# A change to a kernel

A Trainium2 kernel in Tile. Each change is traced through the code before it is run; then its result is given, and at the end why.

## The inputs

From the reference program:

~~~python
D_MODEL = 1024
BATCH = 1
SEQ = 512
DEPTH = 1
CHUNK = 64
N_LEFT_CHUNKS = 8
BAND = (N_LEFT_CHUNKS + 1) * CHUNK
ATT_HEADS = 8
ATT_HEAD_DIM = 64
D_ATT = ATT_HEADS * ATT_HEAD_DIM
D_CONV = D_MODEL // 2
CONV_WIDTH = 3
MAX_REL = 128
N_REL = 2 * MAX_REL + 1
EPS = 1e-6
NEG_BIG = -1e30
IN_SIZES = (D_ATT, D_ATT, D_ATT, D_ATT, D_CONV, D_CONV, D_CONV, D_CONV, D_MODEL, D_MODEL)
IN_COLS = sum(IN_SIZES)
IN_SPLITS = tuple(int(s) for s in np.cumsum(IN_SIZES)[:-1])
DEPTH_2 = 2
HEAD_DIM = 128
N_HEADS_A = 4
A_WIDTH = N_HEADS_A * HEAD_DIM
IDX_HEADS = 8
IDX_DIM = 64
IDX_TOPK_MAX = 256
N_HEADS_B = 4
GLA_DK = 64
GLA_DV = 128
GLA_GATE_RANK = 16
GLA_TAU = 16.0
B_WIDTH = N_HEADS_B * GLA_DV
N_HEADS_C = 8
C_WIDTH = N_HEADS_C * HEAD_DIM
SB_QBLOCK = 128
ROPE_THETA = 500000.0
ROPE_FRACTION = 4
D_FF = 4 * D_MODEL
N_EVEN = (DEPTH_2 + 1) // 2
N_ODD = DEPTH_2 // 2
AB_PROJ = sum(AB_SIZES)
_drawn_inputs = setup_inputs
def setup_inputs(seed=0):
    out = dict(first_inputs(seed))
    for name, value in second_inputs(seed + 1).items():
        if name != "x":
            out[name + "_2"] = value
    return out
def setup_inputs(seed=0):
    import zlib
    import numpy as np
    out = dict(_drawn_inputs(seed))
    spreads = {}
    factors = {'rel_bias': 4.642,
     'conv_b': 4.54,
     'gq_a_2': 8.0,
     'gk_a_2': 8.0,
     'b_gate_2': 2.978,
     'g_gla_2': 6.639,
     'gq_c_2': 8.0,
     'gk_c_2': 8.0}
    for name, (base, spread) in spreads.items():
        noise = np.random.default_rng([zlib.crc32(name.encode()), seed]).standard_normal(out[name].shape)
        drawn = base * np.exp(spread * noise) if base else spread * noise
        out[name] = __import__('jax').numpy.asarray(drawn.astype(out[name].dtype))
    for name, factor in factors.items():
        out[name] = (out[name] * factor).astype(out[name].dtype)
    return out
~~~

## The kernel

This version passes the check below. Parts that the changes do not touch are left out, as marked.

~~~python
from contextlib import ExitStack
import numpy as np
import concourse.bass as bass
import concourse.tile as tile
from concourse import mybir
from concourse.masks import make_identity
F32 = mybir.dt.float32
F32R = mybir.dt.float32r
U8 = mybir.dt.uint8
I32 = mybir.dt.int32
AF = mybir.ActivationFunctionType
ALU = mybir.AluOpType
AX = mybir.AxisListType
P = 128
T = 512
NT = T // P
D = 1024
KD = D // P
EPS = 1e-6
NEG = -1e30
RSQRT_MAGIC = float(0x5F3759DF)
# ... lines 22 to 43 stand in the diff
        def slot(name, dt=F32, tag="s"):
            return sp.tile([P, T], dt, tag=tag, bufs=SLOTS[tag], name=uid(name))
        def psum(name, tag="mm", shape=(P, T)):
            return pp.tile(list(shape), F32, tag=tag, bufs=BANKS[tag], name=uid(name))
        def tiny(name, n=16, tag="t16", bufs=24):
            return tp.tile([P, n], F32, tag=tag, bufs=bufs, name=uid(name))
        def first():
            return tc.high_priority(3000)
        def dump(name, tiles):
            if dbg is not None and name in dbg:
                for i, t_ in enumerate(tiles):
                    nc.sync.dma_start(dbg[name][i], t_)
        def heads(ap, n=4):
            return ap.rearrange("p (h d) -> p h d", h=n)
        xin = A["x"]
# ... lines 59 to 67 left out
        def col(name, i=0):
            o = CV[name][0] + i
            return vec[:, o:o + 1]
# ... lines 71 to 73 left out
        ident = cp.tile([P, P], F32, name="ident")
        make_identity(nc, ident)
        ones = cp.tile([P, 1], F32, name="ones")
        DVE.memset(ones, 1.0)
        ps = psum("warm", "acc")
# ... lines 79 to 87 left out
        DVE.tensor_tensor(gqk, col("gqc"), col("gkc"), op=ALU.mult)
# ... lines 89 to 101 left out
        def split(src, scale=None, tag="s", cols=slice(0, T)):
            hi = slot("hi", F32R, tag)
            lo = slot("lo", F32R, tag)
            if scale is None:
                ACT.activation(hi[:, cols], src[:, cols], AF.Copy)
                DVE.tensor_tensor(lo[:, cols], src[:, cols], hi[:, cols].bitcast(F32), op=ALU.subtract)
            else:
                ACT.activation(hi, src, AF.Copy, scale=scale)
                DVE.scalar_tensor_tensor(lo, src, scale, hi.bitcast(F32), op0=ALU.mult, op1=ALU.subtract)
            return hi, lo
        def scores(ps, q, k):
            PE.matmul(ps, q[0], k[0], start=True, stop=False)
            PE.matmul(ps, q[0], k[1], start=False, stop=False)
            PE.matmul(ps, q[1], k[0], start=False, stop=True)
        def split_w(raw, w, pieces=1):
            kd = raw.shape[1]
            hi = wp.tile([P, kd, w], F32R, tag="whi", bufs=3, name=uid("whi"))
            lo = wp.tile([P, kd, w], F32R, tag="wlo", bufs=3, name=uid("wlo"))
# ... lines 120 to 127 left out
            raw = wp.tile([P, kd, w], F32, tag="raw", bufs=2, name=uid("raw"))
# ... lines 129 to 135 left out
        def later(f):
            pending.append(f)
        def run_pending(last=None):
# ... lines 139 to 142 left out
            with first():
                if last is None:
                    for f in todo:
                        f()
                else:
                    with tc.issue_after(last.ins):
# ... lines 149 to 156 stand in the diff
                if ln[2] > 0:
                    continue
                with tc.issue_after(last.ins):
                    try:
                        n = next(ln[0])
                        ln[2] = ln[1] if n is None else n
                    except StopIteration:
                        lanes.remove(ln)
# ... lines 165 to 173 stand in the diff
                        lanes.remove(ln)
        def fm_tile(hi, lo, mt, xs, evac, i):
            kd = len(xs)
            ps = psum("fm")
            for k in range(kd):
                wh, wl = hi[:, k, mt:mt + P], lo[:, k, mt:mt + P]
                xh, xl = xs[k]
                PE.matmul(ps, wh, xh, start=k == 0, stop=False)
                PE.matmul(ps, wh, xl, start=False, stop=False)
                last = PE.matmul(ps, wl, xh, start=False, stop=k == kd - 1)
# ... lines 184 to 187 left out
        def proj_fm(W, r0, c0, ncols, xs, evac):
            kd = len(xs)
            w = 1024 // kd
            for ch in range(0, ncols, 2 * w):
                cw = min(2 * w, ncols - ch)
                raw = load_raw(kd, cw, (0, W[r0:r0 + kd * P, c0 + ch:c0 + ch + cw]))
                for hf in range(0, cw, w):
                    hi, lo = split_w(raw[:, :, hf:hf + w], w)
# ... lines 196 to 198 left out
        def proj_tok(W, r0, c0, xs, evac, tts=range(NT), pieces=1):
            kd = len(xs)
            pss = {tt: psum("tk") for tt in tts}
            for k0 in range(0, kd, 4):
                raw = load_raw(4, 512, (0, W[r0 + k0 * P:r0 + (k0 + 4) * P, c0:c0 + 512]), pieces=pieces)
                for k2 in range(0, 4, 2):
                    hi, lo = split_w(raw[:, k2:k2 + 2, :], 512, 2 if pieces > 1 and k0 + k2 == 0 else 1)
# ... lines 206 to 222 left out
        class SumSq:
# ... lines 224 to 226 left out
            def add(self, x, scale=1.0):
                if self.n == 0:
                    ACT.activation(self.acc, x, AF.Square, scale=scale)
                else:
                    sq = slot("sq", tag="sq")
# ... lines 232 to 240 left out
        def bcast(c4, name, tag="mm"):
# ... lines 242 to 244 left out
            t_ = slot(name)
# ... lines 246 to 252 left out
        def blk(t_, j):
            return t_[:, j * P:(j + 1) * P]
        def transpose_blocks(s, kmax, eng):
            ps = transposed([(kb, blk(s, kb)) for kb in range(kmax // P)])
            t_ = slot("pTs", tag="pTs")
# ... lines 258 to 265 left out
        def load_step(k):
            ps = transposed([(tt, blk(xblk[k], tt)) for tt in range(NT)], ("S0", "S1", "pT", "acc")[k % 4])
            t_ = "x" if k < 4 else "o"
            hi, lo = slot("hi", F32R, t_), slot("lo", F32R, t_)
# ... lines 270 to 274 left out
            with tc.issue_after(act.ins):
                if k == 0:
                    ACT.activation(sq0, xblk[k], AF.Square)
                else:
                    sq = slot("sq", tag="sq")
# ... lines 280 to 282 left out
        def norm_steps():
            for k in range(2, KD):
                load_x(k)
            for k in range(2, KD):
                with first():
                    load_step(k)
                yield
            s0 = tiny("s0", NT)
            DVE.reduce_sum(s0, heads(sq0), axis=AX.X)
            mean_rsqrt(r0, s0, NT, D)
            yield 16
            r0b = box["r0b"] = bcast(r0, "r0b", "acc")
            for k in range(KD):
                DVE.tensor_tensor(xf[k], xf[k], r0b, op=ALU.mult)
                xn[k] = split(xf[k], col("norm_g", k))
                yield 2
        W = A["w_in"]
        box = {}
        vtok = [None] * NT
# ... lines 302 to 314 stand in the diff
        gen = proj_tok(W, 0, 1024, xu, ev_v, pieces=4)
        with tc.issue_after(act[0].ins):
            next(gen)
        drain(gen)
        drain(proj_fm(W, 0, 0, 512, xu, ev_q))
        finish_lanes()
        drain(proj_fm(W, 0, 512, 512, xn, ev_k))
        with tc.issue_after(box["v"].ins):
            gab = cp.tile([P, 3 * P], F32, name="gab")
            nc.scalar.dma_start(gab, A["gab"])
            ropeA = cp.tile([P, NT, 2, 32], F32, name="ropeA")
# ... lines 326 to 337 stand in the diff
            bias = []
            for h2 in range(4):
                rv = slot("biasr", tag="g")
                for j in range(2):
                    h = 2 * h2 + j
                    nc.scalar.dma_start(rv[:, j * 256:(j + 1) * 256],
                                        bass.AP(tensor=rb.tensor, offset=rb.offset + h * NRB, ap=[[1, P], [1, 256]]))
                b = slot("bias", tag="go")
                DVE.tensor_copy(heads(b, 2), heads(rv, 2)[:, :, ::-1])
                for j in range(2):
                    DVE.memset(b[0:64, j * 256 + 192:(j + 1) * 256], NEG)
                    bias.append(b[:, j * 256:(j + 1) * 256])
        att = []
        def band_attention():
            units = [(tt, h) for tt in range(NT) for h in range(8)]
            st, pts, pa, sums = {}, {}, {}, {}
            for i in range(len(units) + 3):
                if i < len(units):
                    tt, h = units[i]
# ... lines 357 to 366 stand in the diff
                    DVE.tensor_tensor_reduce(out=s[:, kmax - near:kmax], in0=ps[:, kmax - near:kmax],
                                             in1=bias[h][:, 256 - near:], scale=1.0, scalar=-3e38,
                                             op0=ALU.add, op1=ALU.max, accum_out=m1)
                    nm = tiny("nm", 1)
                    if kmax > near:
                        m2 = tiny("m2", 1)
                        DVE.tensor_scalar(s[:, :kmax - near], ps[:, :kmax - near], col("rbc", h), -3e38,
# ... lines 374 to 377 left out
                    ACT.activation(s[:, :kmax], s[:, :kmax], AF.Exp, bias=nm, accum_out=sums[tt][:, h:h + 1])
                if 0 <= i - 2 < len(units):
                    pts[i - 2] = transpose_blocks(st.pop(i - 2), (units[i - 2][0] + 1) * P, ACT if i % 2 else DVE)
                if 0 <= i - 3:
                    tt, h = units[i - 3]
                    pT = pts.pop(i - 3)
                    if h == 0:
                        pa[tt] = psum("pa", "acc")
                    for kb in range(tt + 1):
                        PE.matmul(pa[tt][:, h * 64:(h + 1) * 64], blk(pT, kb), vtok[kb][:, h * 64:(h + 1) * 64],
                                  start=kb == 0, stop=kb == tt)
                    if h == 7:
                        rs = tp.tile([P, 8], F32, tag="sum8r", bufs=2, name=uid("rs"))
                        DVE.reciprocal(rs, sums[tt])
                        a = slot("att", tag="att")
                        DVE.tensor_tensor(heads(a, 8), heads(pa[tt], 8), rs[:, :, None].to_broadcast([P, 8, 64]),
                                          op=ALU.mult)
                        att.append(a)
                yield
        weave(band_attention(), 3, 2)
        gcs, vc = [None] * 4, [None] * 4
        def ev_gc(i, ps):
# ... lines 400 to 406 stand in the diff
            ACT.activation(a, cu[:, 2:], AF.Identity, scale=col("conv_w", 8 + i), bias=col("conv_b", i))
            DVE.scalar_tensor_tensor(a, cu[:, 1:T + 1], col("conv_w", 4 + i), a, op0=ALU.mult, op1=ALU.add)
            DVE.scalar_tensor_tensor(a, cu[:, 0:T], col("conv_w", i), a, op0=ALU.mult, op1=ALU.add)
            vc[i] = a
        def ev_gb(i, ps):
# ... lines 412 to 421 left out
        def ev_zc(i, ps):
            z = silu(ps)
            POOL.tensor_tensor(z, z, vc[i], op=ALU.mult)
# ... lines 425 to 438 left out
        for c in range(4):
# ... lines 440 to 450 left out
            drain(proj_fm(W, 0, 5120 + 256 * c, 256, xn, lambda i, ps, gv=gv: ev_ga(i, ps, gv, "isc")))
            drain(proj_fm(A["w_att_out"], 0, 256 * c, 256, atx, ev_ya))
            drain(proj_fm(A["w_conv_out"], 0, 256 * c, 256, cvx, ev_yc))
# ... lines 454 to 496 left out
        drain(proj_fm(A["w_out"], 0, 0, 1024, mx, ev_x1))
        W = A["w_in_ab"]
        ISQ = float(P) ** -0.5
        def rope(v, nh, tab, tt, half):
            vv = heads(v, nh)[:, :, 0:2 * half].rearrange("p h (a b) -> p h a b", a=2)
            cs = tab[:, tt, 0, :].rearrange("p (a b) -> p a b", a=2)[:, None, :, :].to_broadcast([P, nh, 2, half])
            sn = tab[:, tt, 1, :].rearrange("p (a b) -> p a b", a=2)[:, None, :, :].to_broadcast([P, nh, 2, half])
            t1 = tp.tile([P, nh, 2, half], F32, tag="rope", bufs=4, name=uid("rp"))
            t2 = tp.tile([P, nh, 2, half], F32, tag="rope", bufs=4, name=uid("rp"))
            POOL.tensor_tensor(t1, vv, cs, op=ALU.mult)
            POOL.tensor_tensor(t2, vv[:, :, ::-1, :], sn, op=ALU.mult)
            POOL.tensor_tensor(vv, t1, t2, op=ALU.add)
        def to_fm(tiles, tts, res, name, scale=1.0, tag="s", parts=False):
            lo, hi = min(tts) * P, (max(tts) + 1) * P
            for i in range(4):
                ps = transposed([(tt, blk(tiles[tt], i)) for tt in tts])
                if parts:
                    res[i] = split(ps, tag=tag, cols=slice(lo, hi))
                else:
                    res[i] = slot(name, tag=tag)
                    ACT.activation(res[i][:, lo:hi], ps[:, lo:hi], AF.Copy, scale=scale)
                yield
        iq, iqT = {}, [None] * 4
        def ev_iq(tt, ps):
            iq[tt] = slot("iq", tag="go")
# ... lines 522 to 528 stand in the diff
        smf = slot("smf", tag="isc")
        sm = slot("sm", tag="isc")
        smv = heads(sm)
        wab = cp.tile([P, NT, 8], F32, name="wab")
        wsg = cp.tile([P, NT, 8], F32, name="wsg")
        ik2 = slot("ik2", tag="isc")
        ikT = []
        def small1():
            ps = transposed([(tt, blk(smf, tt)) for tt in range(NT)])
            ACT.activation(sm, ps, AF.Copy)
            DVE.tensor_scalar(wsg, smv[:, :, 64:72], 0.0, 2.0, op0=ALU.is_ge, op1=ALU.mult)
            DVE.tensor_scalar(wsg, wsg, 1.0, None, op0=ALU.subtract)
            DVE.scalar_tensor_tensor(wab, smv[:, :, 64:72], 0.125 * 8.0 ** -0.5, wsg, op0=ALU.mult, op1=ALU.mult)
            for tt in range(NT):
                d = blk(ik2, tt)
                POOL.tensor_copy(d[:, 0:64], smv[:, tt, 0:64])
                rope(d[:, 0:64], 1, ropeI, tt, 8)
# ... lines 546 to 557 stand in the diff
                ACT.activation(ab, ab, AF.Ln, bias=1.0)
                mn = slot("mn", tag="g")
                DVE.tensor_scalar(mn, pg, col("b_gate", hp), 0.0, op0=ALU.add, op1=ALU.min)
                POOL.tensor_tensor(mn, mn, ab, op=ALU.subtract)
                b = slot("Bc")
                for tt in range(NT):
                    DVE.tensor_tensor_scan(blk(b, tt), ones.to_broadcast([P, P]), blk(mn, tt), 0.0, op0=ALU.mult, op1=ALU.add)
                Bc.append(b)
                yield
        def ev_small(i, ps):
            DVE.tensor_tensor(smf, ps, box["t0b"], op=ALU.mult)
            weave(small1(), 1, 4)
            weave(gates(), 3, 2)
        fm_tile(shi, slo, 0, nx, ev_small, 0)
        qb, kb_ = [None] * 2, [None] * 2
        def ev_qb(i, ps):
            qb[i] = slot("qb")
            DVE.scalar_tensor_tensor(qb[i], ps, 0.125, box["t0b"], op0=ALU.mult, op1=ALU.mult)
        def ev_kb(i, ps):
            kb_[i] = slot("kb")
            DVE.tensor_tensor(kb_[i], ps, box["t0b"], op=ALU.mult)
        drain(proj_fm(W, 0, 2120, 256, nx, ev_qb))
        drain(proj_fm(W, 0, 2376, 256, nx, ev_kb))
        n0 = cp.tile([P, P], F32, name="negm0")
        POOL.memset(n0, 0.0)
        POOL.memset(n0[0:64, 64:128], NEG)
        negm = [n0]
        SIDE = ("S0", "S1", "acc")
        def index_scores():
            n = 0
            for tt in (1, 2, 3):
                kmax = (tt + 1) * P
# ... lines 590 to 600 stand in the diff
                        DVE.tensor_scalar(acc[:, :kmax], rl[:, :kmax], wsg[:, tt, h:h + 1], None, op0=ALU.mult)
                    else:
                        DVE.scalar_tensor_tensor(acc[:, :kmax], rl[:, :kmax], wsg[:, tt, h:h + 1], acc[:, :kmax],
                                                 op0=ALU.mult, op1=ALU.add)
# ... lines 605 to 611 stand in the diff
                while len(negm) <= tt + (tt < 3):
                    yield
                acc = negm[tt]
                for r_ in range(16):
                    m8 = tp.tile([P, 8], F32, tag="m8", bufs=4, name=uid("m8"))
                    DVE.max(out=m8, in_=acc[:, :kmax])
                    DVE.match_replace(out=acc[:, :kmax], in_to_replace=m8, in_values=acc[:, :kmax], imm_value=-3e38)
                    yield
                DVE.tensor_scalar(acc[:, :kmax], acc[:, :kmax], -2e38, NEG, op0=ALU.is_gt, op1=ALU.mult)
        def tok_copy(scale, name, tag="s"):
            res = [None] * NT
            def ev(tt, ps):
# ... lines 624 to 630 stand in the diff
                raw_[tt] = slot(name, tag="go")
                ACT.activation(raw_[tt], ps, AF.Copy, scale=T0[:, tt:tt + 1])
                sq = slot("sq", tag="sq")
                ACT.activation(sq, raw_[tt], AF.Square)
                DVE.reduce_sum(ssq[:, tt, :], heads(sq), axis=AX.X)
                if tt < NT - 1:
                    return
                rs_ = cp.tile([P, NT * 4], F32, name=name + "_rs")
                mean_rsqrt(rs_, ssq.rearrange("p t h -> p (t h)"), NT * 4, P)
# ... lines 640 to 670 stand in the diff
            def upper(ap):
                return ap.rearrange("p b (g a m) -> p b g a m", a=2, m=m)[:, :, :, 1, :]
            bv = v4(Bc[hp])
            dl = slot("dl", tag="g")
            dv = v4(dl)
            ref = bv[:, :, 0, m - 1:m]
            POOL.tensor_tensor(dv, bv, ref[:, :, :, None].to_broadcast([P, T // (2 * m), 2, m]), op=ALU.subtract)
            ACT.activation(dv[:, :, 1, :], dv[:, :, 1, :], AF.Exp, scale=1.0 / 16)
            ACT.activation(dv[:, :, 0, :], dv[:, :, 0, :], AF.Exp, scale=-1.0 / 16)
            POOL.tensor_tensor(dv[:, :, 0, :], dv[:, :, 0, :], v4(kb_[hp])[:, :, 0, :], op=ALU.mult)
            for j in range(2):
                r = slice(j * 64, (j + 1) * 64)
                (DVE if j else POOL).tensor_tensor(yz[r, :, j, :].rearrange("p b (g m) -> p b g m", m=m), upper(heads(dl)[r]),
                                   upper(heads(qb[hp])[r]), op=ALU.mult)
            yield
            ps = gram_bank()
            pv = ps.rearrange("p b (j t) -> p b j t", j=2)
            for b in range(NT):
                PE.matmul(ps[:, b, :], blk(dl, b), yz[:, b, :, :], start=True, stop=True)
# ... lines 690 to 696 stand in the diff
                    for o in range(0, P, 2 * m):
                        ACT.activation(g_[o:o + m, :, o + m:o + 2 * m], pv[o:o + m, :, j, o // 2:o // 2 + m], AF.Copy)
        def grams():
            yzs = []
            for i in range(2):
                t_ = slot("yz", tag="pTs")
                POOL.memset(t_, 0.0)
                yzs.append(t_.rearrange("p (b j t) -> p b j t", b=NT, j=2))
            todo = [level(hp, li, m, yzs[hp]) for li, m in enumerate((1, 2, 4, 8, 16, 32, 64)) for hp in range(2)]
            for i in range(2):
                next(todo[i])
            for hp in range(2):
                yield from diagonal(hp)
            for i, lv in enumerate(todo):
                drain(lv)
                if i + 2 < len(todo):
# ... lines 713 to 729 stand in the diff
                bl = heads(Bc[hp])
                tot = bl[:, :, P - 1:P]
                et = tp.tile([P, NT, 1], F32, tag="et", bufs=2, name=uid("et"))
                ACT.activation(et, tot, AF.Exp, scale=1.0 / 16)
                ets.append(et)
                ke = slot("ke", tag="g")
                kev = heads(ke)
                POOL.tensor_tensor(kev, tot.to_broadcast([P, NT, P]), bl, op=ALU.subtract)
                ACT.activation(ke, ke, AF.Exp, scale=1.0 / 16)
                POOL.tensor_tensor(ke, ke, kb_[hp], op=ALU.mult)
                yield 8
                ps = transposed([(b, blk(ke, b)) for b in range(NT - 1)])
                kt = slot("keT", tag="go")
                ACT.activation(kt[:, 0:3 * P], ps[:, 0:3 * P], AF.Copy)
                kes.append(kt)
                yield
# ... lines 746 to 763 left out
        def attend():
            units = [(h, tt) for h in range(4) for tt in range(NT)]
            st, pts, po = {}, {}, {}
            for i in range(len(units) + 3):
                if i < len(units):
                    h, tt = units[i]
                    kmax = (tt + 1) * P
                    ps = psum("S", f"S{i % 2}")
                    PE.matmul(ps[:, :kmax], blk(qaT[h], tt), kaT[h][:, :kmax], start=True, stop=True)
                    s = st[i] = slot("S", tag="Ss")
                    m1 = tiny("m1", 1)
                    DVE.tensor_tensor_reduce(out=s[:, :kmax], in0=ps[:, :kmax], in1=negm[tt][:, :kmax], scale=1.0,
                                             scalar=-3e38, op0=ALU.add, op1=ALU.max, accum_out=m1)
                    nm = tiny("nm", 1)
                    DVE.tensor_scalar(nm, m1, -1.0, None, op0=ALU.mult)
                    sm_ = tiny("sum", 1)
                    ACT.activation(s[:, :kmax], s[:, :kmax], AF.Exp, bias=nm, accum_out=sm_)
                    rc = tiny("rc", 1)
                    DVE.reciprocal(rc, sm_)
                    DVE.tensor_scalar(s[:, :kmax], s[:, :kmax], rc, None, op0=ALU.mult)
                if 0 <= i - 2 < len(units):
                    pts[i - 2] = transpose_blocks(st.pop(i - 2), (units[i - 2][1] + 1) * P, ACT)
                if 0 <= i - 3:
                    h, tt = units[i - 3]
                    pT = pts.pop(i - 3)
                    if tt == 0:
                        po[h] = psum("oa", "acc")
                    for kb in range(tt + 1):
                        PE.matmul(blk(po[h], tt), blk(va[kb], h), blk(pT, kb), start=kb == 0, stop=kb == tt)
                    if tt == NT - 1:
                        oax.append(split(po[h], tag="o"))
                yield
        weave(decayed(), 1, 2)
        vb, ev = tok_copy(T0, "vb")
# ... lines 798 to 805 stand in the diff
        def ev_og(tt, ps):
            a = slot("og", tag="g")
            ACT.activation(a, ps, AF.Copy, scale=T0[:, tt:tt + 1])
            g_ = slot("ogs")
            ACT.activation(g_, a, AF.Sigmoid)
            POOL.tensor_tensor(g_, g_, a, op=ALU.mult)
            POOL.tensor_tensor(heads(g_), heads(g_), gab[:, None, 2 * P:3 * P].to_broadcast([P, 4, P]), op=ALU.mult)
            gs[tt] = g_
        drain(proj_tok(W, 0, 3160, nx, ev_og))
        finish_lanes()
        dump("oa", [x_[0].bitcast(F32) for x_ in oax])
        obx = []
        def decay_out():
            pos, ob = [], []
            so, ro = tiny("so", 16), tiny("ro", 16)
            for tt in range(NT):
                po = psum("ob", ("S0", "S1", "acc", "pT")[tt])
                pos.append(po)
                for hp in range(2):
                    if tt:
                        PE.matmul(po[:, 2 * hp * P:(2 * hp + 2) * P], blk(qes[hp], tt), states[hp][tt], start=True,
                                  stop=False)
                    for h in (2 * hp, 2 * hp + 1):
                        PE.matmul(blk(po, h), gatt[h][:, tt, :], blk(vb[tt], h), start=tt == 0,
                                  stop=tt == 0 or h % 2 == 1)
                sq = slot("sq", tag="sq")
                ACT.activation(sq, po, AF.Square)
                DVE.reduce_sum(so[:, tt * 4:(tt + 1) * 4], heads(sq), axis=AX.X)
                yield
            mean_rsqrt(ro, so, 16, P)
            for tt in (3, 0, 1, 2):
                o_ = slot("ob")
                for h in range(4):
                    DVE.scalar_tensor_tensor(blk(o_, h), blk(pos[tt], h), ro[:, tt * 4 + h:tt * 4 + h + 1],
                                             blk(gs[tt], h), op0=ALU.mult, op1=ALU.mult)
# ... lines 841 to 847 stand in the diff
        def residual(x, ss, gname, nxt, done):
            def ev(i, ps):
                DVE.tensor_tensor(x[i], ps, x[i], op=ALU.add)
                nxt[i] = split(x[i], col(gname, i))
                ss.add(x[i])
# ... lines 853 to 859 left out
        def scale_of(ss, dst, after=None):
# ... lines 861 to 873 left out
        drain(proj_fm(A["w_out_ab"], 0, 0, 1024, oax, add_to(x)))
        ss3 = SumSq()
        drain(proj_fm(A["w_out_ab"], 512, 0, 1024, obx, residual(x, ss3, "gn0", nx3, scale_of(ss3, T3, mk_bcast(T3, "t3b")))))
# ... lines 877 to 894 left out
        for g in range(4):
# ... lines 896 to 898 left out
            drain(proj_fm(A["w_down0"], g * 1024, 0, 1024, hid,
# ... lines 900 to 902 left out
        W = A["w_in_c"]
# ... lines 904 to 911 left out
        def c_side(grp, c0, is_q):
            nm_ = "cq" if is_q else "ck"
            raw_, res = [None] * NT, [None] * 4
            ssq = cp.tile([P, NT, 4], F32, name=uid(nm_ + "ss"))
            rr = []
            def ev(tt, ps):
                raw_[tt] = slot(nm_, tag="go")
                ACT.activation(raw_[tt], ps, AF.Copy)
                sq = slot("sq", tag="sq")
# ... lines 921 to 930 left out
            drain(proj_tok(W, 0, c0, nx4, ev))
            return res, rr
        def stick_breaking(cq, ck, vcv, rq):
            rn = cp.tile([P, NT, 4], F32, name=uid("rn"))
# ... lines 935 to 937 left out
            for i in range(len(units) + 3):
                if i < len(units):
                    h, tt = units[i]
                    kmax = (tt + 1) * P
                    ps = psum("S", f"S{i % 2}")
                    PE.matmul(ps[:, :kmax], blk(cq[h], tt), ck[h][:, :kmax], start=True, stop=True)
                    sg = st[i] = slot("sgp", tag="Ss")
                    sn = slot("sgn", tag="isc")
                    ACT.activation(sn[:, :kmax], ps[:, :kmax], AF.Sigmoid, scale=rn[:, tt, h:h + 1])
                    ACT.activation(sg[:, :kmax], ps[:, :kmax], AF.Sigmoid, scale=rq[:, tt, h:h + 1])
                    dg = slice(kmax - P, kmax)
                    POOL.affine_select(out=sn[:, dg], in_=sn[:, dg], pattern=[[-1, P]], compare_op=ALU.is_gt, fill=1.0,
# ... lines 950 to 956 stand in the diff
                    DVE.tensor_tensor(sg[:, :kmax], sg[:, :kmax], R[:, 1:kmax + 1], op=ALU.mult)
                if 0 <= i - 2 < len(units):
                    ats[i - 2] = transpose_blocks(st.pop(i - 2), (units[i - 2][1] + 1) * P, ACT if i % 2 else DVE)
                if 0 <= i - 3:
                    h, tt = units[i - 3]
                    aT = ats.pop(i - 3)
                    if tt == 0:
                        po[h] = psum("oc", "acc")
                    for kb in range(tt + 1):
                        PE.matmul(blk(po[h], tt), blk(vcv[kb], h), blk(aT, kb), start=kb == 0, stop=kb == tt)
                    if tt == NT - 1:
                        ocx.append(split(po[h], tag="o" if len(ocx) < 4 else "s"))
                yield (3 if i < 3 else None)
        def c_group(grp):
            vcv, ev = tok_copy(T4, "vcv", "s" if grp else "att")
            ck, _ = c_side(grp, 1024 + 512 * grp, False)
            cq, rq = c_side(grp, 512 * grp, True)
            gen = proj_tok(W, 0, 2048 + 512 * grp, nx4, ev)
# ... lines 975 to 978 left out
            drain(gen)
# ... lines 980 to 983 left out
        drain(proj_fm(A["w_out_c"], 0, 0, 1024, ocx[:4], add_to(x)))
        drain(proj_fm(A["w_out_c"], 512, 0, 1024, ocx[4:6], add_to(x)))
        finish_lanes()
        ss5 = SumSq()
        drain(proj_fm(A["w_out_c"], 768, 0, 1024, ocx[6:],
# ... lines 989 to 991 left out
        for g in range(4):
            hid = mlp_up(A["w_up1"], g, nx5, "t5b")
            if g == 0:
                for tt in range(NT):
                    row = []
                    for hf in range(2):
                        ps = transposed([(j, blk(x[hf * 4 + j], tt)) for j in range(4)])
                        t_ = slot("xo", tag="go" if hf else "att")
                        ACT.activation(t_, ps, AF.Copy)
                        row.append(t_)
                    xo.append(row)
            for hf in range(2):
# ... lines 1004 to 1007 left out
                drain(proj_tok(A["w_down1"], g * 1024, hf * 512, hid, ev_o))
def host_arrays(inp):
    a = {n: np.ascontiguousarray(np.asarray(v)) for n, v in inp.items()}
    A = {"x": a["x"][0], "w_in": a["w_in"][0], "w_att_out": a["w_att_out"][0], "w_conv_out": a["w_conv_out"][0],
         "w_out": a["w_out"][0], "w_in_ab": a["w_in_ab_2"][0], "w_gate_up": a["w_gate_up_2"][0],
         "w_out_ab": a["w_out_ab_2"][0], "w_in_c": a["w_in_c_2"][0], "w_out_c": a["w_out_c_2"][0],
         "w_up0": a["w_up_2"][0], "w_up1": a["w_up_2"][1], "w_down0": a["w_down_2"][0], "w_down1": a["w_down_2"][1]}
    def c(v):
        return np.asarray(v).reshape(-1, P).T
# ... lines 1017 to 1022 stand in the diff
    rel = np.clip(np.arange(383) - 127, -128, 128) + 128
    A["rb_ext"] = a["rel_bias"][0][:, rel]
    pos = np.arange(T, dtype=np.float32)
    def rope(rot):
        half = rot // 2
        inv = np.power(np.float32(500000.0), -np.arange(half, dtype=np.float32) * np.float32(2.0) / np.float32(rot))
        ang = (pos[:, None] * inv[None, :].astype(np.float32)).astype(np.float32)
        cs, sn = np.cos(ang), np.sin(ang)
        r = np.stack([np.concatenate([cs, cs], 1), np.concatenate([-sn, sn], 1)], 1)
        return r.reshape(NT, P, 2, rot).transpose(1, 0, 2, 3).astype(np.float32)
# ... lines 1033 to 1039 stand in the diff
    return {n: np.ascontiguousarray(v) for n, v in A.items()}
def kernel(**inputs):
# ... lines 1042 to 1048 stand in the diff
    with tile.TileContext(nc) as tc:
        body(tc, A, out)
    r = run_bass_kernel_spmd(nc, [{f"in_{n}": a for n, a in arrays.items()}], core_ids=[0])
    return r.results[0]["out_0"].reshape(1, T, D)
~~~

## The check

Each version is built for the chip and then run in the instruction-level simulator with its race detector on. The run must end, and the outputs must be finite and agree with the reference within bounds. A version can fail by a data race, a semaphore race, a deadlock, NaN or inf, wrong values, a read of memory that it has not written, or a refusal by the build. The simulator fills memory that was never written with NaN and refuses most reads of bytes that still belong to an earlier tile. Tile gives a tile its slot at its first write; tiles of one tag take their slots in the order in which the code first writes them, while other ready work may be reordered; a deadlock over slots is found when the kernel is built.

## Change 1, to the kernel above

~~~diff
--- before.py
+++ after.py
@@ -22,22 +22,27 @@
 CV = {}
 _o = 0
 for _n, _w in (("norm_g", 8), ("gf", 8), ("gm0", 8), ("gm1", 8), ("gn0", 8), ("gn1", 8),
-               ("conv_w", 12), ("conv_b", 4), ("b_gate", 2), ("gqc", 1), ("gkc", 1), ("rbc", 8)):
+               ("conv_w", 12), ("conv_b", 4), ("b_gate", 2), ("gqc", 1), ("gkc", 1), ("rbc", 8), ("gqr", 1),
+               ("gkr", 1)):
     CV[_n] = (_o, _w)
     _o += _w
 NCV = _o
-SLOTS = {"s": 35, "x": 8, "o": 8, "att": 4, "isc": 3, "go": 6, "Ss": 4, "pTs": 2, "g": 4, "sq": 2}
+SLOTS = {"s": 39, "x": 8, "o": 8, "att": 4, "isc": 3, "go": 6, "Ss": 4, "pTs": 2, "g": 4, "sq": 2}
+FILL = 480
 BANKS = {"mm": 4, "S0": 1, "S1": 1, "pT": 1, "acc": 1}
 def body(tc, A, out, dbg=None):
     nc = tc.nc
     ACT, DVE, PE, POOL = nc.scalar, nc.vector, nc.tensor, nc.gpsimd
     with ExitStack() as es:
+        fp = es.enter_context(tc.tile_pool(name="fill", bufs=1))
+        wp = es.enter_context(tc.tile_pool(name="w", bufs=1))
+        sp = es.enter_context(tc.tile_pool(name="slots", bufs=1))
         cp = es.enter_context(tc.tile_pool(name="const", bufs=1))
-        sp = es.enter_context(tc.tile_pool(name="slots", bufs=1))
         tp = es.enter_context(tc.tile_pool(name="tiny", bufs=1))
-        wp = es.enter_context(tc.tile_pool(name="w", bufs=1))
         pp = es.enter_context(tc.tile_pool(name="ps", bufs=1, space=bass.MemoryType.PSUM))
         cnt = [0]
+        fill = fp.tile([P, FILL], F32, name="fill")
+        nc.gpsimd.memset(fill[:, 0:1], 0.0)
         def uid(s):
             cnt[0] += 1
             return f"{s}_{cnt[0]}"
@@ -149,8 +154,8 @@
                         for f in todo:
                             f()
         lanes = []
-        def weave(gen, every=1, delay=1):
-            lanes.append([gen, every, delay])
+        def weave(gen, every=1, delay=1, name=""):
+            lanes.append([gen, every, delay, name])
         def tick(last):
             for ln in lanes[:]:
                 ln[2] -= 1
@@ -165,9 +170,12 @@
         def drain(gen):
             for _ in gen:
                 pass
-        def finish_lanes():
-            while lanes:
-                for ln in lanes[:]:
+        def finish_lanes(name=None):
+            while True:
+                left = [ln for ln in lanes if name in (None, ln[3])]
+                if not left:
+                    return
+                for ln in left:
                     try:
                         next(ln[0])
                     except StopIteration:
@@ -302,13 +310,18 @@
         def ev_v(tt, ps):
             vtok[tt] = slot("vtok")
             box["v"] = ACT.activation(vtok[tt], ps, AF.Copy, scale=r0[:, tt:tt + 1])
-        qT, kT = [None] * 4, [None] * 4
+        qT, kz = [None] * 4, [None] * 8
+        def pad_rows(t_, j):
+            POOL.memset(t_[64 - 64 * j:128 - 64 * j, :], 0.0)
         def ev_q(i, ps):
             qT[i] = slot("qT")
             DVE.scalar_tensor_tensor(qT[i], ps, 0.125, box["r0b"], op0=ALU.mult, op1=ALU.mult)
         def ev_k(i, ps):
-            kT[i] = slot("kT")
-            ACT.activation(kT[i], ps, AF.Copy)
+            for j in range(2):
+                t_ = kz[2 * i + j] = slot("kz")
+                r = slice(64 * j, 64 * j + 64)
+                pad_rows(t_, j)
+                ACT.activation(t_[r, :], ps[r, :], AF.Copy)
         with first():
             act = [load_step(0), load_step(1)]
         weave(norm_steps(), 3, 2)
@@ -326,12 +339,13 @@
             nc.scalar.dma_start(ropeA, A["ropeA"])
             ropeI = cp.tile([P, NT, 2, 16], F32, name="ropeI")
             nc.scalar.dma_start(ropeI, A["ropeI"])
-            gmask = cp.tile([P, 6, P], U8, name="gmask")
-            for i in range(2):
+            gmask = cp.tile([P, 5, P], U8, name="gmask")
+            for i, n_ in ((0, 3), (3, 2)):
                 gmf = slot("gmf", tag="g")
-                nc.scalar.dma_start(gmf[:, 0:3 * P], A["gmask"][:, 3 * i:3 * i + 3, :])
-                POOL.tensor_copy(gmask[:, 3 * i:3 * i + 3, :], gmf[:, 0:3 * P].rearrange("p (m s) -> p m s", m=3))
+                nc.scalar.dma_start(gmf[:, 0:n_ * P], A["gmask"][:, i:i + n_, :])
+                POOL.tensor_copy(gmask[:, i:i + n_, :], gmf[:, 0:n_ * P].rearrange("p (m s) -> p m s", m=n_))
             wgu = cp.tile([P, 256], F32, name="wgu")
+            POOL.memset(wgu, 0.0)
             nc.scalar.dma_start(wgu[96:112, :], A["w_gate_up"])
             rb = A["rb_ext"]
             NRB = rb.shape[1]
@@ -357,10 +371,8 @@
                     kmax = (tt + 1) * P
                     if h == 0:
                         sums[tt] = tp.tile([P, 8], F32, tag="sum8", bufs=2, name=uid("sums"))
-                    hp, hh = h // 2, (h % 2) * 64
                     ps = psum("S", f"S{h % 2}")
-                    PE.matmul(ps[:, :kmax], blk(qT[hp], tt)[hh:hh + 64, :], kT[hp][hh:hh + 64, :kmax],
-                              start=True, stop=True)
+                    PE.matmul(ps[:, :kmax], blk(qT[h // 2], tt), kz[h][:, :kmax], start=True, stop=True)
                     near = min(kmax, 256)
                     s = st[i] = slot("S", tag="Ss")
                     m1 = tiny("m1", 1)
@@ -400,7 +412,7 @@
             gcs[i] = slot("gc")
             ACT.activation(gcs[i], ps, AF.Copy)
         def ev_u(i, ps):
-            cu = sp.tile([P, T + 2], F32, tag="R", bufs=2, name=uid("cu"))
+            cu = tp.tile([P, T + 2], F32, tag="R", bufs=2, name=uid("cu"))
             DVE.memset(cu[:, 0:2], 0.0)
             DVE.tensor_tensor(cu[:, 2:], ps, gcs[i], op=ALU.mult)
             a = gcs[i]
@@ -522,7 +534,7 @@
             ACT.activation(iq[tt], ps, AF.Copy, scale=T0[:, tt:tt + 1])
             rope(iq[tt], 8, ropeI, tt, 8)
             if tt == NT - 1:
-                weave(to_fm(iq, (1, 2, 3), iqT, "iqT", tag="o", parts=True), 2, 6)
+                weave(to_fm(iq, (1, 2, 3), iqT, "iqT", tag="o", parts=True), 2, 12)
         drain(proj_tok(W, 0, 1536, nx, ev_iq, tts=(1, 2, 3)))
         raw = load_raw(KD, P, (0, W[:, 2048:2176]), (96, W[:, 3144:3160]))
         shi, slo = split_w(raw, P)
@@ -546,12 +558,19 @@
                 POOL.tensor_copy(d[:, 64:128], d[:, 0:64])
             yield 17
             ps = transposed([(tt, blk(ik2, tt)) for tt in range(NT)])
-            ikT.extend(split(ps))
+            for j in range(2):
+                hi, lo = slot("hi", F32R), slot("lo", F32R)
+                r = slice(64 * j, 64 * j + 64)
+                pad_rows(hi.bitcast(F32), j)
+                pad_rows(lo.bitcast(F32), j)
+                ACT.activation(hi[r, :], ps[r, :], AF.Copy)
+                DVE.tensor_tensor(lo[r, :], ps[r, :], hi[r, :].bitcast(F32), op=ALU.subtract)
+                ikT.append((hi, lo))
         Bc = []
         def gates():
             for hp in range(2):
                 pg = psum("pg", "S1")
-                PE.matmul(pg, blk(wgu, hp)[96:112, :], smf[96:112, :], start=True, stop=True)
+                PE.matmul(pg, blk(wgu, hp), smf, start=True, stop=True)
                 ab = slot("ab", tag="g")
                 ACT.activation(ab, pg, AF.Abs, bias=col("b_gate", hp))
                 ACT.activation(ab, ab, AF.Exp, scale=-1.0)
@@ -590,11 +609,9 @@
                 acc = slot("isc", tag="isc")
                 negm.append(acc)
                 for h in range(8):
-                    hp, hh = h // 2, (h % 2) * 64
                     ps = psum("is", SIDE[n % 3])
                     n += 1
-                    scores(ps[:, :kmax], [blk(q_, tt)[hh:hh + 64, :] for q_ in iqT[hp]],
-                           [k_[hh:hh + 64, :kmax] for k_ in ikT])
+                    scores(ps[:, :kmax], [blk(q_, tt) for q_ in iqT[h // 2]], [k_[:, :kmax] for k_ in ikT[h % 2]])
                     rl = slot("rl", tag="Ss")
                     ACT.activation(rl[:, :kmax], ps[:, :kmax], AF.Relu, scale=wab[:, tt, h:h + 1])
                     if h == 0:
@@ -605,7 +622,7 @@
                     yield
                 POOL.memset(acc[0:64, kmax - 64:kmax], -1e38)
                 if tt == 1:
-                    weave(best_keys(), 2, 2)
+                    weave(best_keys(), 2, 2, "keys")
         def best_keys():
             for tt in (1, 2, 3):
                 kmax = (tt + 1) * P
@@ -624,7 +641,15 @@
                 res[tt] = slot(name, tag=tag)
                 ACT.activation(res[tt], ps, AF.Copy, scale=scale[:, tt:tt + 1])
             return res, ev
-        def qk_side(c0, gofs, post, name):
+        def gained(gofs, name):
+            t_ = cp.tile([P, NT, 2, 32], F32, name=name)
+            g_ = gab[:, gofs:gofs + 32]
+            POOL.tensor_tensor(t_[:, :, 0, :], ropeA[:, :, 0, :], g_[:, None, :].to_broadcast([P, NT, 32]), op=ALU.mult)
+            for j in range(2):
+                POOL.tensor_tensor(t_[:, :, 1, 16 * j:16 * j + 16], ropeA[:, :, 1, 16 * j:16 * j + 16],
+                                   g_[:, None, 16 - 16 * j:32 - 16 * j].to_broadcast([P, NT, 16]), op=ALU.mult)
+            return t_
+        def qk_side(c0, tab, gcol, post, name):
             raw_, res = [None] * NT, [None] * NT
             ssq = cp.tile([P, NT, 4], F32, name=name + "_ss")
             def ev(tt, ps):
@@ -640,31 +665,34 @@
                 if post != 1.0:
                     DVE.tensor_scalar(rs_, rs_, post, None, op0=ALU.mult)
                 for t2 in range(NT):
-                    for h in range(4):
-                        v = blk(raw_[t2], h)
-                        DVE.scalar_tensor_tensor(v, v, rs_[:, t2 * 4 + h:t2 * 4 + h + 1], gab[:, gofs:gofs + P],
-                                                 op0=ALU.mult, op1=ALU.mult)
-                    rope(raw_[t2], 4, ropeA, t2, 16)
-                weave(to_fm(raw_, range(NT), res, name + "T"), 3, 24)
+                    v = heads(raw_[t2])
+                    DVE.tensor_tensor(v, v, rs_[:, t2 * 4:t2 * 4 + 4, None].to_broadcast([P, 4, P]), op=ALU.mult)
+                    rope(raw_[t2], 4, tab, t2, 16)
+                weave(to_fm(raw_, range(NT), res, name + "T", gcol), 3, 24, "qk")
             drain(proj_tok(W, 0, c0, nx, ev))
             return res
-        gatt = []
-        for h in range(4):
-            g_ = slot("gatt", tag="att")
-            POOL.memset(g_, 0.0)
-            gatt.append(heads(g_))
+        gatt = [heads(slot("gatt", tag="att")) for _ in range(4)]
+        hsel = cp.tile([P, 2], F32, name="hsel")
+        POOL.memset(hsel, 0.0)
+        POOL.memset(hsel[0:64, 0:1], 1.0)
+        POOL.memset(hsel[64:128, 1:2], 1.0)
         ngr = [0]
         def gram_bank():
             ngr[0] += 1
-            return psum("gr", SIDE[ngr[0] % 3], (P, NT, P))
+            return psum("gr", SIDE[ngr[0] % 2], (P, NT, P))
         def diagonal(hp):
+            own = slot("own", tag="g")
+            POOL.tensor_tensor(own, kb_[hp], qb[hp], op=ALU.mult)
+            yield
+            ps = gram_bank()
+            for b in range(NT):
+                PE.matmul(ps[:, b, 0:2], blk(own, b), hsel, start=True, stop=True)
+            dsb = tp.tile([P, NT, 2], F32, tag="dsb", bufs=2, name=uid("dsb"))
+            DVE.tensor_copy(dsb, ps[:, :, 0:2])
             for j in range(2):
-                ps = gram_bank()
                 for b in range(NT):
-                    PE.matmul(ps[:, b, :], blk(kb_[hp], b)[j * 64:(j + 1) * 64, :], blk(qb[hp], b)[j * 64:(j + 1) * 64, :],
-                              start=True, stop=True)
-                DVE.copy_predicated(gatt[2 * hp + j], gmask[:, 0, :][:, None, :].to_broadcast([P, NT, P]), ps)
-                yield
+                    ACT.activation(gatt[2 * hp + j][:, b, :], ident, AF.Copy, scale=dsb[:, b, j:j + 1])
+            yield
         def level(hp, li, m, yz):
             def v4(t_):
                 return t_.rearrange("p (g a m) -> p g a m", a=2, m=m)
@@ -690,7 +718,7 @@
             for j in range(2):
                 g_ = gatt[2 * hp + j]
                 if m <= 16:
-                    msk = upper(gmask[:, li + 1:li + 2, :])
+                    msk = upper(gmask[:, li:li + 1, :])
                     DVE.copy_predicated(upper(g_), msk.to_broadcast([P, NT, 64 // m, m]),
                                         pv[:, :, j, :].rearrange("p b (g m) -> p b g m", m=m))
                 else:
@@ -713,17 +741,16 @@
                     next(todo[i + 2])
                 yield
         weave(index_scores(), 1, 9)
-        weave(grams(), 5, 18)
-        kaT = qk_side(512, P, 1.0, "ka")
-        qaT = qk_side(0, 0, ISQ, "qa")
+        kaT = qk_side(512, gained(P, "ropeK"), col("gkr"), 1.0, "ka")
+        qaT = qk_side(0, gained(0, "ropeQ"), col("gqr"), ISQ, "qa")
+        weave(grams(), 5, 3, "grams")
         va, ev = tok_copy(T0, "va")
         drain(proj_tok(W, 0, 1024, nx, ev))
-        finish_lanes()
         qes, kes, states = [], [], [[None] * NT for _ in range(2)]
         ets = []
         def decayed():
             for hp in range(2):
-                qe = slot("qe", tag="g")
+                qe = slot("qe")
                 ACT.activation(qe, Bc[hp], AF.Exp, scale=1.0 / 16)
                 POOL.tensor_tensor(qe, qe, qb[hp], op=ALU.mult)
                 qes.append(qe)
@@ -798,8 +825,9 @@
         gen = proj_tok(W, 0, 2632, nx, ev)
         for _ in range(3):
             next(gen)
-        finish_lanes()
-        weave(attend(), 3, 1)
+        finish_lanes("keys")
+        finish_lanes("qk")
+        weave(attend(), 2, 1)
         drain(gen)
         weave(sum_states(), 4, 2)
         gs = [None] * NT
@@ -841,7 +869,7 @@
                 ob.append(o_)
             ob = ob[1:] + ob[:1]
             dump("ob", ob)
-            yield 16
+            yield 19
             for i in range(4):
                 obx.append(split(transposed([(tt, blk(ob[tt], i)) for tt in range(NT)])))
                 yield 2
@@ -950,7 +978,7 @@
                                        base=0, channel_multiplier=1)
                     POOL.affine_select(out=sg[:, dg], in_=sg[:, dg], pattern=[[-1, P]], compare_op=ALU.is_gt, fill=0.0,
                                        base=0, channel_multiplier=1)
-                    R = sp.tile([P, T + 2], F32, tag="R", bufs=2, name=uid("R"))
+                    R = tp.tile([P, T + 2], F32, tag="R", bufs=2, name=uid("R"))
                     POOL.memset(R[:, kmax:kmax + 1], 1.0)
                     DVE.tensor_tensor_scan(R[:, 0:kmax][:, ::-1], sn[:, :kmax][:, ::-1], zero.to_broadcast([P, kmax]), 1.0,
                                            op0=ALU.mult, op1=ALU.add)
@@ -1017,6 +1045,8 @@
     parts = [c(a["norm_g"][0]), c(a["final_norm_g"]), c(a["g_mix_2"][0]), c(a["g_mix_2"][1]), c(a["g_ffn_2"][0]),
              c(a["g_ffn_2"][1]), c(a["conv_w"][0]), c(a["conv_b"][0]), c(a["b_gate_2"][0]), c(a["gq_c_2"][0]),
              c(a["gk_c_2"][0]), np.broadcast_to(a["rel_bias"][0][:, 256][None, :], (P, 8))]
+    for n_ in ("gq_a_2", "gk_a_2"):
+        parts.append(np.concatenate([np.ones(32, np.float32), a[n_][0][32:]])[:, None])
     A["vec"] = np.concatenate(parts, axis=1)
     rows = np.concatenate([a["gq_a_2"][0], a["gk_a_2"][0], a["g_gla_2"][0]])
     A["gab"] = np.broadcast_to(rows[None, :], (P, 3 * P))
@@ -1033,7 +1063,7 @@
     A["ropeA"] = rope(32)
     A["ropeI"] = rope(16)
     s, t = np.arange(P)[:, None], np.arange(P)[None, :]
-    ms = [s == t]
+    ms = []
     for m in (1, 2, 4, 8, 16):
         ms.append((s // (2 * m) == t // (2 * m)) & (s % (2 * m) < m) & (t % (2 * m) >= m))
     A["gmask"] = np.stack(ms, 1).astype(np.float32)
@@ -1042,7 +1072,7 @@
     import concourse.bacc as bacc
     from concourse.bass_utils import run_bass_kernel_spmd
     arrays = host_arrays(inputs)
-    nc = bacc.Bacc("TRN2", target_bir_lowering=False, num_devices=1)
+    nc = bacc.Bacc("TRN2", target_bir_lowering=False, num_devices=1, dynamic_dma_scratch_size=2048)
     A = {n: nc.dram_tensor(f"in_{n}", a.shape, mybir.dt.from_np(a.dtype), kind="ExternalInput").ap()
          for n, a in arrays.items()}
     out = nc.dram_tensor("out_0", (T, D), F32, kind="ExternalOutput").ap()
~~~

### Trace

**Step 1. Hunks in order.**
1. Constants: `vec` gains two columns, tag "s" goes from 35 to 39, and pool order changes. A 1920 B `fill` tile is added with one column memset.
2. `weave` and `finish_lanes` take a name.
3. `kT` (4 tiles) becomes `kz` (8 half-zero tiles, tag "s").
4. `gmask` has 5 masks, and `wgu` is zeroed first.
5. Band scores contract 128 rows.
6. `cu` and `R` move to `tp`.
7. The iqT lane delay goes from 6 to 12.
8. `ikT` becomes two zero-padded (hi, lo) pairs, and the gate matmul contracts 128 rows.
9. Index scores contract 128 rows, and `best_keys` is named "keys".
10. `qk_side` takes gained rope tables and a gain column.
11. `gatt` loses its memset. `diagonal` uses `own`, `hsel`, `dsb`. `gram_bank` uses S0/S1 only.
12. `grams` starts after `qaT`, the `finish_lanes()` after `va` goes, and `qe` moves to "s".
13. Before `attend`, only "keys" and "qk" are finished, and `attend` steps every 2 ticks.
14. `decay_out` yields 19. Host columns and masks change, and DMA scratch is 2048.

**Step 2. Space.** Four more "s" slots add 4·2048 = 8192 B, and `fill` adds 1920 B. The rope tables add 2·4·2·32·4 = 4096 B. One mask less returns 128 B, and small tiles add little. The scratch cut from 16 KiB returns 14336 B if the setting governs that area. The growth roughly matches it; the full total cannot be formed, as some widths are left out.

**Step 3. Padded keys.** For j=0 `pad_rows` clears rows 64:128 and the copy writes 0:64; for j=1 the reverse. Every row of `kz[2*i+j]` is written before `kz[h]` is read. The other head's q rows meet zeros, and q is finite, so the sum is that of head h. `ikT[h % 2]` with `iqT[h // 2]` follows the same rule, and hi and lo both get zeros through a bitcast, which are exact in either format.

**Step 4. Gates.** Are rows of `smf` outside 96:112 unwritten? `DVE.tensor_tensor(smf, ps, box["t0b"])` writes all 128. `POOL.memset(wgu, 0.0)` precedes the DMA of rows 96:112 on the same tile, an overlap that Tile orders. The product is unchanged.

**Step 5. Masks and host.** `ms` starts empty, so level li uses `gmask[:, li]`; five masks cover m=1..16. The loads (0, 3) and (3, 2) cover 0..4. The host appends (P, 1) columns after `rbc`, matching `gqr`, `gkr`.

**Step 6. Rope with gain.** Output a of a rotated pair is v_a·g_a·cos + v_b·g_b·sin. Table row 1 at half 0 takes `g_[16:32]` and at half 1 takes `g_[0:16]`, which is the swapped gain. Columns 32 onward get their gain from `gqr`/`gkr`, whose first 32 entries are one. After transposition, partitions are head dimensions, so a per-partition scale is right.

**Step 7. gatt without memset.** Does a predicated copy meet unwritten bytes? In `grams`, `next(todo[i])` stops at the `yield` before any `g_` write. `diagonal` then writes each `gatt[2*hp+j][:, b, :]` for b=0..3 from `ident` with a scale. All 512 columns are written before the levels. `own` summed over the 64 rows chosen by `hsel` is the diagonal term.

**Step 8. Lane names.** `name in (None, ln[3])` selects all when name is None. Could "keys" spin alone on `while len(negm) <= ...`? `index_scores` needs 9 + 24 ticks from the start of the ka projection. Three projections pass first, so `negm` is complete on any plausible tick rate.

**Step 9. What the removed finish held.** Formerly every lane, `grams` included, ended before `attend`. Now `grams` is named "grams", and neither `finish_lanes("keys")` nor `finish_lanes("qk")` touches it. Which single-purpose resources are shared?
- Bank "acc": `attend` holds `po[h]` over four units. `gram_bank` now cycles `SIDE[ngr[0] % 2]`, so no clash.
- Tag "g": two `dl`, one `ke` or `own`, one `og` make at most 4 of 4.
- Tag "pTs": `grams` writes `t_ = slot("yz", tag="pTs")` twice, and `SLOTS["pTs"]` is 2. Each is rewritten and read by every level of its own `hp`, up to that `hp`'s last. `transpose_blocks`, called by `attend`, writes `slot("pTs", tag="pTs")`.

**Step 10. Does grams end before attend in code order?** Its advances: two per `diagonal` (4), then 14 levels, so the last level is drained at advance 18, tick 3 + 5·17 = 88 after qa. The tick lines of `proj_tok` are left out. One tick per (k, tt) group would give 8·4 = 32 per projection. The old numbers fit: 18 + 5·17 = 103 against three projections of 32. So do the new ones: `attend` needs about 19·2 = 38 ticks, against the tail of vb plus og. Between qa and `attend` stand va (32) and at most most of vb, about 56 ticks. At tick 56 advance 11 has run, and about seven levels remain. `grams` would end before `attend` only above roughly 50 ticks per projection. The switch of `gram_bank` away from "acc" also points to an intended overlap.

**Step 11. Can reordering rescue it?** Attend step 2 needs a "pTs" slot, free only after the last read of a `yz`. Other ready work may still go. The transposed block waits in its PSUM tile, so later transposes soon stop. S tiles in "Ss" then fill 4 slots: units 1 to 4. Unit 5 cannot write `s`, so its scores hold bank S1; unit 6 holds S0. `gram_bank` tiles of levels coded after these follow them in the order of S0/S1. With two attend steps per five ticks roughly, units 5 and 6 are coded after about two levels, while several levels remain. Those levels wait for S0/S1, the banks wait for "Ss", "Ss" for the transpose, the transpose for "pTs", and "pTs" for those levels. The circle is closed.

**Step 12. Remaining.** `qe` in "s" adds two long-lived tiles against four more slots. `cu` and `R` keep one tag and 2 buffers in `tp`. `decay_out` follows `finish_lanes()`, so `gatt` is complete there.

**Step 13. Weighing.** Values, masks, padding and first writes hold on the printed lines. The one fault is the "pTs" pair held by `yz` while `attend` asks for it, and a build would meet it as a slot cycle. It rests on the unseen tick rate, but the printed delays agree with about 32 per projection. A deadlock found at build is the forecast.

Verdict before the run: it deadlocks (chance of passing: 27 in 100).

### Result

The version deadlocked.

~~~text
DeadlockException: Deadlock detected!
Tile R_1755_8764 (needed by I-8765, InstMemset from kernel.py::982) is waiting for a slot of tag 'R' of pool 'tiny' (bufs=2); all of that tag's slots are held by R_1747_8718, R_1751_8741.
Tile pTs_1049_4948 (needed by I-4949, InstActivation from kernel.py::267) is waiting for a slot of tag 'pTs' of pool 'slots' (bufs=2); all of that tag's slots are held by yz_938_4397, yz_939_4399.
Tile tr_1058_4982 (needed by I-4983, InstMatmult from kernel.py::259) is waiting for a slot of tag 'pT' of pool 'ps' (bufs=1); all of that tag's slots are held by tr_1048_4946.
Tile S_1084_5049 (needed by I-5051, InstCustomDveAnt from kernel.py::802) is waiting for a slot of tag 'Ss' of pool 'slots' (bufs=4); all of that tag's slots are held by S_1037_4918, S_1043_4936, S_1053_4972, S_1073_5015.
Tile S_1104_5123 (needed by I-5124, InstMatmult from kernel.py::799) is waiting for a slot of tag 'S1' of pool 'ps' (bufs=1); all of that tag's slots are held by S_1083_5047.
Tile S_1117_5168 (needed by I-5169, InstMatmult from kernel.py::799) is waiting for a slot of tag 'S0' of pool 'ps' (bufs=1); all of that tag's slots are held by S_1093_5089.
Tile og_1208_5493 (needed by I-5494, InstActivation from kernel.py::836) is waiting for a slot of tag 'g' of pool 'slots' (bufs=4); all of that tag's slots are held by dl_1051_4963, dl_1092_5079, dl_1116_5161, dl_1145_5262.
Tile raw_1284_5854 (needed by I-5855, InstDMACopy from kernel.py::138) is waiting for a slot of tag 'raw' of pool 'w' (bufs=2); all of that tag's slots are held by raw_1242_5659, raw_1264_5762.
Tile whi_1250_5702 (needed by I-5704, InstActivation from kernel.py::129) is waiting for a slot of tag 'whi' of pool 'w' (bufs=3); all of that tag's slots are held by whi_1217_5520, whi_1238_5627, whi_1243_5661.
If the tiles on a line above must be live at the same time, raise bufs= for their tag or give some of them another tag.
  line 1079, in kernel: with tile.TileContext(nc) as tc:
~~~

## Trying a fix

Steps 9 and 11 found it: pTs_1049_4948 waits for the two "pTs" slots held by yz_938_4397 and yz_939_4399; tr_1058, S_1084, S_1104 and S_1117 queue behind it. The "R" pair of `tp`, idle between `cu` and `R`, fits `yz` without space.

~~~diff
--- before.py
+++ after.py
@@ -728,5 +728,5 @@
             yzs = []
             for i in range(2):
-                t_ = slot("yz", tag="pTs")
+                t_ = tp.tile([P, T], F32, tag="R", bufs=2, name=uid("yz"))
                 POOL.memset(t_, 0.0)
                 yzs.append(t_.rearrange("p (b j t) -> p b j t", b=NT, j=2))
~~~

`attend` gets both "pTs" slots, so its banks and the remaining levels can advance together. `cu` is finished and `R` is coded later, so two `yz` meet two slots and need 512 of 514 columns; the space total stays. A left-out user of "R", or an "s" shortage from `qe` and from `qb`, `kb_` and `Bc` living longer, could still show. The message names no wait on "s", which favours a pass. Chance of passing: 82 in 100.

The patched version passed the check.

The pass confirms the cure: `yz` leaves "pTs", and the overlap of `grams` with `attend` stays, at the same space. It does not show which left-out lines use "R". That no other line needs the pair between `cu` and `R` was a guess at them. What is given up: the first two `R` tiles must now wait for the `yz` pair's release. The patched version was not run on a chip.

## Why change 1 failed

A pair of tiles held until its lane ends must not share a two-slot tag with tiles that other code needs before that lane can end. The rule comes from Tile's slots: one is free only after its tile's last use, and tiles of one tag are first written in code order. Before the change, the bare `finish_lanes()` after `va` ended `grams` before `attend` was coded, and so kept the two users apart. The bare call just before `weave(attend(), 3, 1)`, which the change narrows to "keys" and "qk", would have done the same.

On a chip. The build stops while the instructions are being ordered, so no program exists and nothing reaches a chip.

The trace in hindsight. The forecast was right, by the right cause. Steps 9 to 11 decided it.

False steps:
- Step 2: "2·4·2·32·4 = 4096 B" multiplies out to 2048 B, 1024 B per table. The growth from the slots, `fill` and the tables is then 12160 B, not 14208 B, against the 14336 B returned.

Step 9's count for tag "g" is not refuted. In code order at most two `dl` tiles are in use. The four that hold the tag in the message are likely tiles of levels that the ring keeps from finishing.

Step 10 rested on left-out tick lines and a guessed 32 ticks per projection. The result settles its question, since `dl` tiles are still coded among `attend`'s units, but not the number itself. Step 8's timing rested on the same guess. Step 2's space doubt is settled by the patched version, which needs the same space as the failing one and passed.

To carry over. When a change removes or narrows a call that finishes background work, list the tags and banks that this work holds for its whole length. Check whether the code now overlapping it rotates through the same slots while also holding the banks that the work needs to finish.
